# A change to a kernel

A Trainium2 kernel in Tile. Each change is traced through the code before it is run; then its result is given, and at the end why.

## The inputs

From the reference program:

~~~python
D_MODEL = 1024
BATCH = 1
SEQ = 512
DEPTH = 2
EPS = 1e-6
CONV_WIDTH = 3
A_HEADS = 8
A_HEAD_DIM = 64
A_WIDTH = A_HEADS * A_HEAD_DIM
POOL_WINDOWS = (2, 4, 8, 16)
B_GROUPS = len(POOL_WINDOWS)
B_GROUP_DIM = 128
B_WIDTH = B_GROUPS * B_GROUP_DIM
EVEN_IN = 3 * A_WIDTH + B_WIDTH
EVEN_MIX = A_WIDTH + B_WIDTH
CHUNK = 128
C_HEADS = 8
C_HEAD_DIM = 128
C_WIDTH = C_HEADS * C_HEAD_DIM
D_FF = 2816
N_EVEN = (DEPTH + 1) // 2
N_ODD = DEPTH // 2
kernel_name = "hybrid_conv_pool_sgu_trunk"
_drawn_inputs = setup_inputs
def setup_inputs(seed: int = 0) -> dict:
    key = jax.random.key(seed)
    ks = jax.random.split(key, 20)
    f32 = jnp.float32
    nrm = lambda k, shape, s: jax.random.normal(k, shape, f32) * s
    return {
        "x": nrm(ks[0], (BATCH, SEQ, D_MODEL), 1.0),
        "norm_mix": 1.0 + nrm(ks[1], (DEPTH, D_MODEL), 0.05),
        "norm_ffn": 1.0 + nrm(ks[2], (DEPTH, D_MODEL), 0.05),
        "final_norm": 1.0 + nrm(ks[3], (D_MODEL,), 0.05),
        "w_in_even": nrm(ks[4], (N_EVEN, D_MODEL, EVEN_IN), D_MODEL ** -0.5),
        "conv_a": nrm(ks[5], (N_EVEN, CONV_WIDTH, A_WIDTH), CONV_WIDTH ** -0.5),
        "w_pool": nrm(ks[6], (N_EVEN, B_GROUPS, B_GROUP_DIM, B_GROUP_DIM), B_GROUP_DIM ** -0.5),
        "pool_scale": 1.0 + nrm(ks[7], (N_EVEN, B_WIDTH), 0.1),
        "w_out_even": nrm(ks[8], (N_EVEN, EVEN_MIX, D_MODEL), EVEN_MIX ** -0.5),
        "w_in_odd": nrm(ks[9], (N_ODD, D_MODEL, 2 * C_WIDTH), D_MODEL ** -0.5),
        "sgu_norm": 1.0 + nrm(ks[10], (N_ODD, C_WIDTH), 0.05),
        "w_spatial": nrm(ks[11], (N_ODD, C_HEADS, CHUNK, CHUNK), CHUNK ** -0.5),
        "b_spatial": 1.0 + nrm(ks[12], (N_ODD, C_HEADS, CHUNK), 0.05),
        "w_out_odd": nrm(ks[13], (N_ODD, C_WIDTH, D_MODEL), C_WIDTH ** -0.5),
        "w_ffn_gate": nrm(ks[14], (DEPTH, D_MODEL, D_FF), D_MODEL ** -0.5),
        "w_ffn_up": nrm(ks[15], (DEPTH, D_MODEL, D_FF), D_MODEL ** -0.5),
        "conv_ffn": nrm(ks[16], (DEPTH, CONV_WIDTH, D_FF), CONV_WIDTH ** -0.5),
        "b_conv_ffn": nrm(ks[17], (DEPTH, D_FF), 0.02),
        "w_ffn_down": nrm(ks[18], (DEPTH, D_FF, D_MODEL), D_FF ** -0.5),
    }
def setup_inputs(seed=0):
    import zlib
    import numpy as np
    out = dict(_drawn_inputs(seed))
    spreads = {}
    factors = {'sgu_norm': 4.152, 'b_spatial': 2.868, 'b_conv_ffn': 5.152}
    for name, (base, spread) in spreads.items():
        noise = np.random.default_rng([zlib.crc32(name.encode()), seed]).standard_normal(out[name].shape)
        drawn = base * np.exp(spread * noise) if base else spread * noise
        out[name] = __import__('jax').numpy.asarray(drawn.astype(out[name].dtype))
    for name, factor in factors.items():
        out[name] = (out[name] * factor).astype(out[name].dtype)
    return out
~~~

## The kernel

This version passes the check below. Parts that the changes do not touch are left out, as marked.

~~~python
from contextlib import ExitStack
import concourse.bass as bass
import concourse.tile as tile
from concourse import mybir
from concourse._compat import with_exitstack
from concourse.masks import make_identity
F32 = mybir.dt.float32
F32R = mybir.dt.float32r
BF16 = mybir.dt.bfloat16
AF = mybir.ActivationFunctionType
ALU = mybir.AluOpType
PSUM = bass.MemoryType.PSUM
P = 128
D = 1024
S = 512
NK = D // P
NT = S // P
FF = 2816
NF = FF // P
EPS = 1e-6
WINDOWS = (2, 4, 8, 16)
PAD = 16
WARM = 8
LINE = 64
@with_exitstack
def tile_trunk(ctx: ExitStack, tc: tile.TileContext, x, norm_mix, norm_ffn, final_norm,
# ... lines 27 to 32 left out
    cp = ctx.enter_context(tc.tile_pool(name="cp", bufs=1))
    wp = ctx.enter_context(tc.tile_pool(name="wp", bufs=1))
    tp = ctx.enter_context(tc.tile_pool(name="tp", bufs=2))
    ps_mm = ctx.enter_context(tc.tile_pool(name="ps_mm", bufs=7, space=PSUM))
    ps_aux = ctx.enter_context(tc.tile_pool(name="ps_aux", bufs=1, space=PSUM))
    def mm_bank(name):
        return ps_mm.tile([P, 512], F32, tag="mm", name=name)
    def aux_bank(name):
        return ps_aux.tile([P, 512], F32, tag="aux", name=name)
    idle = tp.tile([P, 512], BF16, tag="rstd", name="idle")
# ... lines 43 to 46 left out
    ident = cp.tile([P, P], F32, name="ident")
    make_identity(nc, ident)
    small = cp.tile([P, LINE], F32, name="small")
    ones = small[:, :1]
    nc.gpsimd.memset(ones, 1.0)
    def params0():
        return params("0", [
            ("ca", conv_rows(conv_a[0]), 12), ("psc", rows_of(pool_scale[0]), 4),
            ("ffn", rows_of(norm_ffn[0]), NK), ("cf", conv_rows(conv_ffn[0]), 3 * NF),
            ("bf", rows_of(b_conv_ffn[0]), NF)])
    def params1():
        return params("1", [
            ("mix", rows_of(norm_mix[1]), NK), ("bsp", b_spatial[0], NK),
            ("ffn", rows_of(norm_ffn[1]), NK), ("cf", conv_rows(conv_ffn[1]), 3 * NF),
            ("bf", rows_of(b_conv_ffn[1]), NF)])
    inorder = tc.keep_in_program_order
# ... lines 63 to 67 left out
    def params(layer, rows_, queue=nc.sync):
        rows = sum(n for _, _, n in rows_)
        pk = cp.tile([P, P], F32, tag="pk", bufs=1, name=f"pk{layer}")
        at, views = 0, {}
# ... lines 72 to 75 left out
        ps = aux_bank(f"prm_ps{layer}")
        nc.tensor.transpose(ps[:, :rows], pk[:rows, :], ident[:rows, :rows])
        sb = cp.tile([P, P], F32, tag="prm0" if layer == "0" else "prm1", name=f"prm{layer}")
        nc.vector.tensor_copy(sb[:, :rows], ps[:, :rows])
        def col(key, i):
            return sb[:, views[key] + i : views[key] + i + 1]
        return col
    def rows_of(ap):
        return ap.rearrange("(r p) -> r p", p=P)
    def conv_rows(ap):
        return ap.rearrange("w (r p) -> (w r) p", p=P)
    def fetch(src, a, b, name):
        raw = wp.tile([P, a, b], F32, tag="raw", bufs=4, name=f"raw_{name}")
        nc.sync.dma_start(raw, src)
        return raw, a, b, name
    def weights(src, a, b, name):
        return parts(*fetch(src, a, b, name))
    def summed(raw, a, b, name):
        hi = wp.tile([P, a, b], F32R, tag="whi", bufs=6, name=f"whi_{name}")
        lo = wp.tile([P, a, b], F32R, tag="wlo", bufs=6, name=f"wlo_{name}")
        nc.scalar.activation(lo, raw, AF.Copy, scale=-1.0)
        nc.gpsimd.dma_start(lo, raw, accum_op=ALU.add)
        nc.scalar.activation(hi, raw, AF.Copy)
        return hi, lo
    def parts(raw, a, b, name):
        hi = wp.tile([P, a, b], F32R, tag="whi", bufs=6, name=f"whi_{name}")
        lo = wp.tile([P, a, b], F32R, tag="wlo", bufs=6, name=f"wlo_{name}")
        nc.scalar.activation(hi, raw, AF.Copy)
        nc.vector.tensor_tensor(lo, raw, hi.bitcast(F32), ALU.subtract)
        return hi, lo
    def mm3(ps, lhs, rhs, start, stop):
        nc.tensor.matmul(ps, lhs[0], rhs[0], start=start, stop=False)
        nc.tensor.matmul(ps, lhs[0], rhs[1], start=False, stop=False)
        nc.tensor.matmul(ps, lhs[1], rhs[0], start=False, stop=stop)
    def group(name, outs, ks, lhs, rhs, tail, on_done, before=None, at_end=None):
        banks = {}
        head = max(0, len(ks) - tail)
        order = [(i, j) for i in range(head) for j in outs]
        order += [(i, j) for j in outs for i in range(head, len(ks))]
        at = -1
        for i, j in order:
            if i > at and before is not None:
                before(ks[i])
            at = max(at, i)
            if j not in banks:
                banks[j] = mm_bank(f"{name}_{j}")
            mm3(banks[j], lhs(ks[i], j), rhs(ks[i], j), i == 0, i == len(ks) - 1)
            if i == len(ks) - 1 and at_end is None:
                on_done(j, banks[j])
        if at_end is not None:
            at_end()
            for j in outs:
                on_done(j, banks[j])
    h = [cp.tile([P, S], F32, tag=f"h{k}", name=f"h{k}") for k in range(NK)]
    hg = [(cp.tile([P, S], F32R, name=f"hgh{k}"), cp.tile([P, S], F32R, name=f"hgl{k}"))
          for k in range(NK)]
    def hg_k(k):
        return hg[k][0], hg[k][1]
    class Norm:
        def __init__(self, name, gain, apart=False):
            self.name, self.gain, self.n, self.apart = name, gain, 0, apart
            self.ssq = tp.tile([P, S], F32, tag="ssq", bufs=1, name=f"ssq_{name}")
        def add(self, k):
            g = self.gain(k)
            nc.scalar.activation(hg[k][0], h[k], AF.Copy, scale=g)
            nc.vector.scalar_tensor_tensor(hg[k][1], h[k], g, hg[k][0].bitcast(F32),
                                           op0=ALU.mult, op1=ALU.subtract)
            self.square(k)
        def square(self, k, order=lambda ins: ins):
            if self.n == 0:
                order(nc.scalar.activation(self.ssq, h[k], AF.Square))
            elif self.n == NK - 1 and self.apart:
                self.last = tp.tile([P, S], F32, tag="rstd", name=f"last_{self.name}")
                order(nc.scalar.activation(self.last, h[k], AF.Square))
            else:
                sq = tp.tile([P, S], F32, tag="sq", name=f"sq_{self.name}{k}")
                order(nc.scalar.activation(sq, h[k], AF.Square))
                nc.gpsimd.tensor_tensor(self.ssq, self.ssq, sq, ALU.add)
            self.n += 1
        def rstd_tokens(self):
            ps = aux_bank(f"sst_{self.name}")
            for t in range(NT):
                ts_ = slice(t * P, (t + 1) * P)
                nc.tensor.matmul(ps[:, t : t + 1], self.ssq[:, ts_], ones, start=True, stop=False)
                nc.tensor.matmul(ps[:, t : t + 1], self.last[:, ts_], ones, start=False, stop=True)
            self.cols = inv_sqrt_cols(ps[:, :NT], NT, f"{self.name}t")
        def rstd_spread(self):
            ps = aux_bank(f"ssr_{self.name}")
            for t in range(NT):
                nc.tensor.transpose(ps[:, t * P : (t + 1) * P],
                                    self.cols[:, t : t + 1].to_broadcast([P, P]), ident)
            r = tp.tile([P, S], F32, tag="rstd", name=f"rstd_{self.name}")
            nc.scalar.copy(r, ps)
            return r
        def rstd_cols(self):
            ps = aux_bank(f"ssc_{self.name}")
            for t in range(NT):
                nc.tensor.matmul(ps[:, t : t + 1], self.ssq[:, t * P : (t + 1) * P],
                                 ones, start=True, stop=True)
            return inv_sqrt_cols(ps[:, :NT], NT, f"{self.name}c")
    def work(key, n, name):
        if n == S:
            return tp.tile([P, S], F32, tag="sq", name=f"{key}_{name}")
        return tp.tile([P, LINE], F32, tag=key, bufs=1, name=f"{key}_{name}")[:, :n]
    def newton(ms, n, name, r):
        sd = work("sd", n, name)
        nc.scalar.activation(sd, ms, AF.Sqrt)
        nc.vector.reciprocal(r, sd)
        nc.vector.tensor_tensor(ms, ms, r, ALU.mult)
        nc.vector.scalar_tensor_tensor(ms, ms, -0.5, r, op0=ALU.mult, op1=ALU.mult)
    def inv_sqrt(r, ss, n, name):
        ms = work("ms", n, name)
        nc.vector.tensor_scalar(ms, ss, 1.0 / D, EPS, op0=ALU.mult, op1=ALU.add)
        newton(ms, n, name, r)
        nc.vector.scalar_tensor_tensor(r, ms, 1.5, r, op0=ALU.add, op1=ALU.mult)
    def inv_sqrt_cols(ss, n, name):
        r = tp.tile([P, LINE], F32, tag="rc", name=f"rc_{name}")[:, :n]
        inv_sqrt(r, ss, n, name)
        return r
    def split(pool, src, name, scale=1.0, tag="a", bufs=None):
        hi = pool.tile([P, S], F32R, tag=f"{tag}hi", bufs=bufs, name=f"{name}_hi")
        lo = pool.tile([P, S], F32R, tag=f"{tag}lo", bufs=bufs, name=f"{name}_lo")
        nc.scalar.activation(hi, src, AF.Copy, scale=scale)
        if isinstance(scale, float):
            nc.vector.tensor_tensor(lo, src, hi.bitcast(F32), ALU.subtract)
        else:
            nc.vector.scalar_tensor_tensor(lo, src, scale, hi.bitcast(F32),
                                           op0=ALU.mult, op1=ALU.subtract)
        return hi, lo
    def conv3(dst, src, w0, w1, w2):
        nc.vector.tensor_scalar_mul(dst, src[:, 0:S], w0)
        nc.vector.scalar_tensor_tensor(dst, src[:, 1 : S + 1], w1, dst, op0=ALU.mult, op1=ALU.add)
        nc.vector.scalar_tensor_tensor(dst, src[:, 2 : S + 2], w2, dst, op0=ALU.mult, op1=ALU.add)
    NPADDED = 3
    ROW = S + PAD
    rows3 = cp.tile([P, NPADDED * ROW + PAD], F32, name="rows3")
# ... lines 212 to 215 left out
    def padded_tile():
        turn[0] += 1
        return padded[turn[0] % NPADDED]
    def project(name, w, acts, ks, norm, before=None):
        for gi in range(2):
            c0 = gi * 512
            chunks = {}
            for i in range(0, len(ks), 2):
# ... lines 224 to 227 left out
                chunks[k0], chunks[k0 + 1] = (hi, lo, 0), (hi, lo, 1)
            def lhs(k, j):
                hi, lo, n = chunks[k]
                cs = slice(j * P, (j + 1) * P)
                return hi[:, n, cs], lo[:, n, cs]
            def done(j, ps):
                k = gi * 4 + j
                nc.vector.tensor_tensor(h[k], ps, h[k], ALU.add)
                if norm is not None:
                    norm.add(k)
# ... lines 238 to 240 left out
    def in_fetch(name, w, c0, k, n):
        return fetch(w[k * P : (k + n) * P, c0 : c0 + 512].rearrange("(k p) c -> p k c", p=P),
                     n, 512, f"{name}_{k}")
    def in_parts(chunks, k, raw):
        hi, lo = parts(*raw)
        for i in range(raw[1]):
            chunks[k + i] = hi[:, i, :], lo[:, i, :]
    def in_group(name, w, c0, lhs_is_weight, on_done, tail, chunks=None, before=None):
        if chunks is None:
            chunks = {}
            for k in range(0, NK, 2):
                in_parts(chunks, k, in_fetch(name, w, c0, k, 2))
        def wt(k, j):
            cs = slice(j * P, (j + 1) * P)
            return chunks[k][0][:, cs], chunks[k][1][:, cs]
        def wt_wide(k, j):
            return chunks[k]
        def tokens(k, j):
            cs = slice(j * P, (j + 1) * P)
            return hg[k][0][:, cs], hg[k][1][:, cs]
# ... lines 261 to 264 left out
    def mixer0():
        nonlocal prm0
        w = w_in_even[0]
        with tc.tile_pool(name="m0", bufs=1) as mp:
# ... lines 269 to 272 left out
            def load(k, n):
                t = mp.tile([P, NT, n * P], F32, tag="four", bufs=5, name=f"xt{k}")
                nc.sync.dma_start(
                    t, x[:, k * P : (k + n) * P].rearrange("(t p) d -> p t d", p=P))
                for i in range(n):
                    xt[k + i] = t[:, :, i * P : (i + 1) * P]
                raws[k] = in_fetch("z", w, 1536, k, n)
# ... lines 280 to 282 left out
            def turn(k):
# ... lines 284 to 286 left out
                if k in raws:
                    raw, a, b, name = raws.pop(k)
                    hi = wp.tile([P, a, b], F32R, tag="whi", bufs=6, name=f"whi_{name}")
                    lo = wp.tile([P, a, b], F32R, tag="wlo", bufs=6, name=f"wlo_{name}")
# ... lines 291 to 303 left out
            def ahead(k):
                for i in (0, 1) if k == 0 else (k + 1,):
                    if i < NK:
                        turn(i)
            W = S + PAD
# ... lines 309 to 312 left out
            def z_copy(g, ps):
                zs[g] = mp.tile([P, S + LINE], F32, tag="z", bufs=2, name=f"z{g}")[:, :W]
                nc.gpsimd.memset(zs[g][:, :PAD], 0.0)
                nc.scalar.copy(zs[g][:, PAD:], ps)
            def z_done(g, ps):
                if g == 0:
                    norm.rstd_tokens()
                elif g == 2:
                    rstd[0] = norm.rstd_spread()
                    z_pool(0)
                    z_pool(1)
                z_copy(g, ps)
                if g > 1:
                    z_pool(g)
            def z_pool(g):
# ... lines 328 to 330 left out
                while step < win:
                    s2 = mp.tile([P, S + LINE], F32, tag="zs", bufs=3, name=f"zs{g}_{step}")[:, :W]
# ... lines 333 to 336 left out
                pl = mp.tile([P, S], F32, tag="pl", bufs=2, name=f"pl{g}")
# ... lines 338 to 345 left out
            wpl = mp.tile([P, 4, P], F32, name="wpl")
            nc.sync.dma_start(wpl, w_pool[0].rearrange("g c d -> c g d"))
            wpl_hi = mp.tile([P, 4, P], F32R, name="wpl_hi")
            wpl_lo = mp.tile([P, 4, P], F32R, name="wpl_lo")
# ... lines 350 to 352 left out
            def c_done(j, ps):
                if j % 2 == 0:
                    ac["pair"] = mp.tile([P, 2, S], F32, tag="four", bufs=5, name=f"ac{j}")
                t = ac["pair"][:, j % 2, :]
                nc.vector.tensor_tensor(t, ps, rstd[0], ALU.mult)
                nc.gpsimd.tensor_tensor(t, t, rstd[0], ALU.mult)
                ac[j] = t
            in_group("ac", w, 512, True, c_done, 4)
            cv = {}
            def v_done(j, ps):
                p = padded_tile()
                nc.vector.tensor_tensor(p[:, 2:], ps, ac[j], ALU.mult)
                if j % 2 == 0:
                    cv["pair"] = mp.tile([P, 2, S], F32, tag="four", bufs=5, name=f"cv{j}")
                t = cv["pair"][:, j % 2, :]
                conv3(t, p, *(prm0("ca", 4 * i + j) for i in range(3)))
                nc.gpsimd.tensor_tensor(t, t, rstd[0], ALU.mult)
                cv[j] = t
# ... lines 371 to 375 left out
            def b_done(j, ps):
                nc.vector.tensor_tensor(cv[j], ps, cv[j], ALU.mult)
                mix[j] = split(mp, cv[j], f"ya{j}", tag="mix", bufs=8)
# ... lines 379 to 382 left out
    PARTS = (((0, 2), 0, 2), ((4,), 2, 6), ((6, 8), 6, 10), ((10, 12), 10, 14),
             ((14, 16), 14, 18), ((18, 20), 18, 22))
    HALF = S // 2
    NP = NK // 2
    PAIRS = [k for i in range(NP) for k in (i, i + NP)]
    def ffn_weights(layer, f, order):
        cs = slice(f * P, (f + 2) * P)
        return {(key, half): fetch(
            (w_ffn_gate if key == "g" else w_ffn_up)[layer][half * 512 : (half + 1) * 512, cs]
            .rearrange("(k p) c -> p k c", p=P), 4, 256, f"{key}{layer}_{f}_{half}")
            for key, half in order}
    class Ffn:
        def __init__(self, layer, prm, norm, ap, sums, kept=()):
            self.layer, self.prm, self.ap, self.acts = layer, prm, ap, {}
            self.norm, self.sums = norm, sums
            self.t23, self.t41 = {}, {}
            self.rows, self.kept = {}, kept
        def conv(self, t, ft):
            ap, prm, n = self.ap, self.prm, f"{self.layer}_{ft}"
            c = tp.tile([P, S], F32, tag="sq", name=f"c{n}")
            nc.scalar.activation(c, t[:, 0:S], AF.Copy, scale=prm("cf", ft))
            for i in (1, 2):
                nc.vector.scalar_tensor_tensor(c, t[:, i : S + i], prm("cf", i * NF + ft), c,
                                               op0=ALU.mult, op1=ALU.add)
            return c
        def silu(self, c, ft):
            f = ft - ft % 2
            if f not in self.rows:
                self.rows[f] = self.ap.tile([P, 2, S], F32, tag="s", bufs=3,
                                            name=f"s{self.layer}_{f}")
            s = self.rows[f][:, ft % 2, :]
            nc.scalar.activation(s, c, AF.Silu, bias=self.prm("bf", ft))
            return s
        def act(self, ft, s):
            if ft not in self.kept:
                self.acts[ft] = split(self.ap, s, f"a{self.layer}_{ft}", tag="a",
                                      bufs=4 if self.layer == 0 else 3)
        def pair_weights(self, f, order, by_dma=""):
            ch = {}
            for key, half in order:
                name = f"{key}{self.layer}_{f}_{half}"
                raw = wp.tile([P, 4, 2 * P], F32, tag="raw", bufs=4, name=f"raw_{name}")
                w = (w_ffn_gate if key == "g" else w_ffn_up)[self.layer][:, f * P : (f + 2) * P]
                w = w.rearrange("(h k p) c -> p h k c", h=2, p=P)
                for h_ in range(2):
                    nc.sync.dma_start(raw.rearrange("p (k h) c -> p h k c", h=2)[:, h_],
                                      w[:, h_, 2 * half : 2 * half + 2])
                ch[key, half] = (summed if key in by_dma else parts)(raw, 4, 2 * P, name)
            return ch
        def direct(self, f, normed, sets, ch, before=lambda i, j: None):
            layer = self.layer
            banks = {}
# ... lines 435 to 461 left out
        def normalize(self, kp):
            n, r = f"{self.layer}_{kp}", self.r
            x = self.ap.tile([P, 2, S], F32, tag="sum", bufs=3, name=f"x{n}")
            for i, k in enumerate((kp, kp + NP)):
                nc.vector.scalar_tensor_tensor(x[:, i, :], h[k], self.prm("ffn", k), r,
                                               op0=ALU.mult, op1=ALU.mult)
            def halves(dst, src):
                nc.scalar.activation(dst[0], src, AF.Copy)
                nc.vector.tensor_tensor(dst[1], src, dst[0].bitcast(F32), ALU.subtract)
# ... lines 471 to 474 left out
            t = self.ap.tile([P, 4, HALF], F32, tag="sum", bufs=3, name=f"t{n}")
# ... lines 476 to 480 left out
            t41 = self.ap.tile([P, 2, 2, HALF], F32R, name=f"t41_{n}")
# ... lines 482 to 489 left out
        def moving(self, product, kp):
            if product in (1, 2, 3):
                k = kp if product == 1 else kp + NP
                c = slice(HALF, S) if product == 3 else slice(0, HALF)
                return hg[k][0][:, c], hg[k][1][:, c]
            if product in (6, 7):
                return tuple(t[:, product - 6, :] for t in self.t23[kp])
            return tuple(t[:, {4: 0, 5: 1}[product], :] for t in self.t41[kp])
        BANK = {1: "a", 6: "a", 7: "a", 4: "a", 5: "e", 3: "e", 2: "b"}
        def multiply(self, banks, name, product, weights_):
            at = self.BANK[product]
            first = at not in banks
            if first:
                banks[at] = mm_bank(f"{name}{at}")
            ps = banks[at][:, :HALF]
            hi, lo = weights_
            for kp in range(NP):
                b_hi, b_lo = self.moving(product, kp)
                a_hi, a_lo = hi[:, kp, :], lo[:, kp, :]
                for l, r, end in ((a_hi, b_hi, False), (a_hi, b_lo, False),
                                  (a_lo, b_hi, kp == NP - 1)):
                    nc.tensor.matmul(ps, l, r, start=first, stop=end, skip_group_check=True)
                    first = False
            return ps
        def unit(self, name):
            return [wp.tile([P, 2, 4, P], F32R, tag=f"w{x}", bufs=6, name=f"w{x}_{name}")
                    for x in ("hi", "lo")]
        def halves(self, hi, lo, src):
            nc.scalar.activation(hi, src, AF.Copy)
            nc.vector.tensor_tensor(lo, src, hi.bitcast(F32), ALU.subtract)
        def both(self, f):
# ... lines 521 to 523 left out
            def put(key, product, hi_lo, i):
                stat[key, product] = hi_lo[0][:, i], hi_lo[1][:, i]
# ... lines 526 to 529 left out
            for key in "gu":
                r0, r1 = raws[key, 0][0], raws[key, 1][0]
                s12, s34 = (ap.tile([P, 2, 4, P], F32, tag="sum", bufs=3, name=f"{x}{key}_{n}")
# ... lines 533 to 550 left out
            kept = ap.tile([P, 3, HALF], F32, tag="kept", bufs=1, name=f"kept{n}")
# ... lines 552 to 580 left out
            nc.vector.tensor_tensor(s[1][:, HALF:], kept[:, 2, :], s[1][:, HALF:], ALU.mult)
            nc.vector.tensor_tensor(s[1][:, :HALF], pending["u", 4], s[1][:, :HALF], ALU.mult)
            self.act(f + 1, s[1])
            s0 = s[0].rearrange("p (a b) -> p a b", a=2)
            nc.vector.tensor_tensor(s0, kept[:, :2, :], s0, ALU.mult)
            self.act(f, s[0])
        def seven(self, f):
            layer, ap, n = self.layer, self.ap, f"{self.layer}_{f}"
            raws = ffn_weights(layer, f, [(key, half) for key in "ug" for half in range(2)])
            r0, r1 = raws["u", 0][0], raws["u", 1][0]
            stat = {}
            def pair(name):
                return self.unit(f"{name}_{n}")
            halves = self.halves
            def put(product, hi_lo, i):
                stat[product] = hi_lo[0][:, i], hi_lo[1][:, i]
# ... lines 597 to 600 left out
            s23 = ap.tile([P, 2, 4, P], F32, tag="sum", bufs=3, name=f"s23_{n}")
            s14 = ap.tile([P, 2, 4, P], F32, tag="sum", bufs=3, name=f"s14_{n}")
# ... lines 603 to 619 left out
            banks = {}
            def multiply(product):
                return self.multiply(banks, f"u{n}", product, stat[product])
            def gates(half):
                for k in PAIRS[half * 4 : half * 4 + 4]:
                    for j in range(2):
                        if j not in banks:
                            banks[j] = mm_bank(f"g{j}{n}")
                        hi, lo = gate[k // 4]
                        c = slice(j * P, (j + 1) * P)
                        mm3(banks[j], (hi[:, k % 4, c], lo[:, k % 4, c]), hg_k(k),
                            k == PAIRS[0], k == PAIRS[-1])
            kept = ap.tile([P, 3, HALF], F32, tag="kept", bufs=1, name=f"kept{n}")
            def keep(i, ps):
                nc.scalar.copy(kept[:, i, :], ps)
            def add(i, ps):
                nc.vector.tensor_tensor(kept[:, i, :], ps, kept[:, i, :], ALU.add)
            keep(0, multiply(1))
            gates(0)
            keep(1, multiply(6))
            gates(1)
            c, s = [], []
# ... lines 642 to 645 left out
            keep(2, multiply(7))
            for j in range(2):
                s.append(self.silu(c[j], f + j))
            ps = multiply(5)
            p2 = multiply(2)
            add(2, ps)
            add(0, p2)
            ps = multiply(4)
            nc.vector.tensor_tensor(s[1][:, HALF:], kept[:, 2, :], s[1][:, HALF:], ALU.mult)
            nc.vector.tensor_tensor(s[1][:, :HALF], ps, s[1][:, :HALF], ALU.mult)
            self.act(f + 1, s[1])
            add(1, multiply(3))
            s0 = s[0].rearrange("p (a b) -> p a b", a=2)
            nc.vector.tensor_tensor(s0, kept[:, :2, :], s0, ALU.mult)
            self.act(f, s[0])
        def hidden(self, f, before=lambda i, j: None):
            if f == 0:
                def first(i, j):
                    before(i, j)
                    if (i, j) == (1, 0):
                        self.norm.rstd_tokens()
                    elif (i, j) == (2, 2):
                        self.r = self.norm.rstd_spread()
                ch = self.pair_weights(0, [("g", 0), ("u", 0), ("g", 1), ("u", 1)])
                rest = self.direct(0, False, (range(4),), ch, first)
                self.ch = self.pair_weights(2, [("g", 0), ("g", 1), ("u", 0), ("u", 1)], "g")
                for kp in range(NP):
                    self.normalize(kp)
                rest()
            elif f == 2:
                self.direct(2, True, ((0, 1), (2, 3)), self.ch)()
            elif f % 4 == 2 or f == 4:
                self.both(f)
            else:
                self.seven(f)
    def ffn0(norm):
        nonlocal prm1
        with tc.tile_pool(name="f0", bufs=1) as ap:
            def sums(kp):
                return [ap.tile([P, 2, HALF], F32R, name=f"t23{i}_{kp}") for i in "hl"]
            ffn = Ffn(0, prm0, norm, ap, sums)
            nxt = None
            for groups, a, b in PARTS:
                for f in groups:
                    ffn.hidden(f)
                if b == NF:
                    prm1 = params1()
                    nxt = Norm("m1", lambda k: prm1("mix", k))
                project(f"d0_{a}", w_ffn_down[0], ffn.acts, list(range(a, b)), nxt)
            return nxt
    def mixer1(norm):
        w = w_in_odd[0]
        with tc.tile_pool(name="m1", bufs=1) as mp:
            g_bc = mp.tile([P, 1, D], F32, name="g_bc")
            nc.scalar.dma_start(g_bc, sgu_norm.rearrange("(o l) d -> o l d", o=1)
                                .to_broadcast([P, 1, D]))
            ws = mp.tile([P, NK, P], F32, tag="v", bufs=4, name="ws")
# ... lines 703 to 705 left out
            wsT_hi = mp.tile([P, NK, P], F32R, name="wsT_hi")
            wsT_lo = mp.tile([P, NK, P], F32R, name="wsT_lo")
# ... lines 708 to 717 left out
            def r_of(t):
                if not rcol:
                    rcol.append(norm.rstd_cols())
                return rcol[0][:, t : t + 1]
            v = [mp.tile([P, D], F32, tag="v", bufs=4, name=f"v{t}") for t in range(NT)]
            ssv = mp.tile([P, 4, PAD], F32, name="ssv")[:, :, :NT]
            def v_done(half):
                def done(t, ps):
                    dst = v[t][:, half * 512 : (half + 1) * 512]
                    nc.scalar.activation(dst, ps, AF.Gelu, scale=r_of(t))
                    sq = tp.tile([P, S], F32, tag="sq", name=f"sqv{half}_{t}")
                    nc.scalar.activation(sq, dst, AF.Square, accum_out=ssv[:, half, t : t + 1])
                return done
# ... lines 731 to 735 left out
            for half in range(2):
                hi = mp.tile([P, NT, S], F32R, tag="vn", bufs=4, name=f"vnh{half}")
                lo = mp.tile([P, NT, S], F32R, tag="vn", bufs=4, name=f"vnl{half}")
# ... lines 739 to 746 left out
            def u_done(half):
                u[half] = mp.tile([P, NT, S], F32, tag="u", bufs=2, name=f"u{half}")
                def done(t, ps):
                    nc.scalar.activation(u[half][:, t, :], ps, AF.Gelu, scale=r_of(t))
                return done
            def by_chunk(ap):
                return ap.rearrange("p (n c) -> p n c", c=P)
            def spatial(j):
                ps = mm_bank(f"sp{j}")
                cs = slice(j % 4 * P, (j % 4 + 1) * P)
                mm3(ps, (wsT_hi[:, j, :], wsT_lo[:, j, :]),
                    (vn[j // 4][0][:, :, cs], vn[j // 4][1][:, :, cs]), True, True)
                if j % 2 == 0:
                    gt["pair"] = mp.tile([P, 2, S], F32, tag="v", bufs=4, name=f"gt{j}")
                g = by_chunk(gt["pair"][:, j % 2, :])
                nc.vector.tensor_tensor(
                    g, by_chunk(ps),
                    g_bc[:, :, j * P : (j + 1) * P].to_broadcast([P, NT, P]), ALU.mult)
                gt[j] = g
            def gated(j):
                nc.vector.scalar_tensor_tensor(
                    gt[j], gt[j], prm1("bsp", j), u[j // 4][:, :, j % 4 * P : (j % 4 + 1) * P],
                    op0=ALU.add, op1=ALU.mult)
            def turned(j):
                half, i = j // 4, j % 4
                if i == 0:
                    mix["t", half] = [mp.tile([P, 4, S], F32R, tag="vn", bufs=4,
                                              name=f"mx{half}_{n}") for n in range(2)]
                ps = mm_bank(f"mT{j}")
                for t in range(NT):
                    nc.tensor.transpose(ps[:, t * P : (t + 1) * P], gt[j][:, t, :], ident)
                hi, lo = (x[:, i, :] for x in mix["t", half])
                nc.scalar.activation(hi, ps, AF.Copy)
                nc.vector.tensor_tensor(lo, ps, hi.bitcast(F32), ALU.subtract)
                mix[j] = hi, lo
# ... lines 782 to 786 left out
            def first_half(k):
                if 2 <= k < 6:
                    turned(k - 2)
# ... lines 790 to 792 left out
            def second_half(k):
                if 1 <= k < 4:
                    for j in ((4,), (5,), (6, 7))[k - 1]:
                        turned(j)
# ... lines 797 to 799 left out
    def ffn1(norm):
        with tc.tile_pool(name="f1", bufs=1) as ap:
            def sums(kp):
                return [cp.tile([P, 2, HALF], F32R, tag=f"h{k}", name=f"t23_{k}")
                        for k in (kp, kp + NP)]
            ffn = Ffn(1, prm1, norm, ap, sums, range(2, 18))
            acts = ffn.acts
            y_all = ap.tile([P, NT, D], F32, name="y")
            y = [y_all[:, t, :] for t in range(NT)]
            ssf = ap.tile([P, NT, PAD], F32, name="ssf")[:, :, :2]
            def turn_residual(t, half):
                ps = mm_bank(f"hT{t}_{half}")
                for i in range(4):
                    nc.tensor.transpose(ps[:, i * P : (i + 1) * P],
                                        h[half * 4 + i][:, t * P : (t + 1) * P], ident)
                nc.scalar.copy(y[t][:, half * 512 : (half + 1) * 512], ps)
            def before(i, j):
                if i < 2:
                    turn_residual(j, i)
            def down(a):
                g1, g2 = ffn.rows[a], ffn.rows[a + 2]
                name = f"dn{a}"
                def part(src, n, order=inorder):
                    hi = ap.tile([P, 2, HALF], F32R, tag="ahi", bufs=3, name=f"hi{n}_{a}")
                    lo = ap.tile([P, 2, HALF], F32R, tag="alo", bufs=3, name=f"lo{n}_{a}")
                    order(nc.scalar.activation(hi, src, AF.Copy))
                    order(nc.vector.tensor_tensor(lo, src, hi.bitcast(F32), ALU.subtract))
                    stat[n] = hi, lo
                def block(r, c):
                    rows = slice((a + 2 * r) * P, (a + 2 * r + 2) * P)
                    return fetch(w_ffn_down[1][rows, c * 512 : (c + 1) * 512]
                                 .rearrange("(k p) c -> p k c", p=P), 2, 512, f"{name}_{r}{c}")
                def minus(dst, x, y_, order=inorder):
                    order(nc.vector.tensor_tensor(dst, x, y_, ALU.subtract))
                def free(ins):
                    return ins
                a11, a21 = g1[:, :, :HALF], g1[:, :, HALF:]
                a12, a22 = g2[:, :, :HALF], g2[:, :, HALF:]
                b11, b21, b12, b22 = block(0, 0), block(1, 0), block(0, 1), block(1, 1)
                mov, stat, banks = {}, {}, {}
                def multiply(product, at, half, c):
                    (hi, lo), (whi, wlo) = stat[product], mov[product]
                    for i in range(2):
                        first = (at, i) not in banks
                        if first:
                            banks[at, i] = mm_bank(f"{name}{at}{i}")
                        ps = banks[at, i]
                        ts_ = slice(i * P, (i + 1) * P)
                        for k in range(2):
                            for l, r, end in ((hi, whi, False), (hi, wlo, False),
                                              (lo, whi, k == 1)):
                                nc.tensor.matmul(ps, l[:, k, ts_], r[:, k, :], start=first,
                                                 stop=end, skip_group_check=True)
                                first = False
                        dst = y[2 * half + i][:, c * 512 : (c + 1) * 512]
                        inorder(nc.vector.tensor_tensor(dst, ps, dst, ALU.add))
                mov[1] = parts(*b11)
                part(a11, 1, free)
                mov[2] = parts(*b21)
                t1, t4, t3 = b11[0], b21[0], b12[0]
                minus(t1, b12[0], b11[0], free)
                t2 = ap.tile([P, 2, 512], F32, tag="sum", bufs=3, name=f"t2_{a}")
                minus(t2, b22[0], t1, free)
                mov[6] = summed(t2, 2, 512, f"{name}_t2")
                mov[5] = summed(t1, 2, 512, f"{name}_t1")
                minus(t3, b22[0], b12[0], free)
                mov[7] = summed(t3, 2, 512, f"{name}_t3")
                minus(t4, b21[0], t2, free)
                s1, s2 = (tp.tile([P, 2, HALF], F32, tag="rstd", name=f"as{i}_{a}")
                          for i in range(2))
                part(a12, 2)
                inorder(nc.vector.tensor_tensor(s1, a21, a22, ALU.add))
                minus(s2, s1, a11)
                part(s2, 6)
                multiply(1, "a", 0, 0)
                part(s1, 5)
                minus(s1, a11, a21)
                multiply(2, "b", 0, 0)
                part(s1, 7)
                mov[3] = parts(*b22)
                multiply(6, "a", 0, 1)
                minus(s2, a12, s2)
                part(s2, 3)
                multiply(5, "e", 1, 1)
                part(a22, 4)
                mov[4] = summed(t4, 2, 512, f"{name}_t4")
                multiply(7, "a", 1, 1)
                multiply(3, "e", 0, 1)
                multiply(4, "a", 1, 0)
            for groups, a, b in PARTS:
                for f in groups:
                    ffn.hidden(f, before=before)
                last = b == NF
                if a in (2, 6, 10, 14):
                    down(a)
                    continue
                if last:
                    fin = wp.tile([P, D], F32, tag="raw", bufs=4, name="fin")
# ... lines 898 to 902 left out
                for ft in range(a, b):
                    ch[ft] = weights(w_ffn_down[1][ft * P : (ft + 1) * P, :]
                                     .rearrange("(k p) c -> p k c", p=P), 1, D, f"dn1_{ft}")
                def lhs(ft, j):
                    ts_ = slice((j // 2) * P, (j // 2 + 1) * P)
                    return acts[ft][0][:, ts_], acts[ft][1][:, ts_]
                def rhs(ft, j):
                    c = slice((j % 2) * 512, (j % 2 + 1) * 512)
                    return ch[ft][0][:, 0, c], ch[ft][1][:, 0, c]
                yf = {}
                def done(j, ps):
# ... lines 914 to 918 left out
                    sq = tp.tile([P, S], F32, tag="sq", name=f"sqf{j}")
                    ss = ssf[:, t, half : half + 1]
                    nc.scalar.activation(sq, dst, AF.Square, accum_out=ss)
                    if half == 0:
                        yf["pair"] = ap.tile([P, 2, S], F32, tag="s", bufs=3, name=f"yf{j}")
                    yf[half] = yf["pair"][:, half, :]
                    nc.vector.tensor_tensor(yf[half], dst, fin[:, half * 512 : (half + 1) * 512],
                                            ALU.mult)
                    if half == 0:
                        nc.vector.tensor_scalar(ss, ss, 1.0 / D, EPS, op0=ALU.mult, op1=ALU.add)
                        return
                    ms = ssf[:, t, 0:1]
                    nc.vector.scalar_tensor_tensor(ms, ss, 1.0 / D, ms, op0=ALU.mult, op1=ALU.add)
                    r = tp.tile([P, LINE], F32, tag="rc", name=f"rc_fin{t}")[:, :1]
# ... lines 933 to 940 left out
    def group8(name, ks, lhs, rhs, tail, on_done):
        banks = {}
        head = max(0, len(ks) - tail)
        order = [(i, j) for i in range(head) for j in range(8)]
        order += [(i, j) for j in range(8) for i in range(head, len(ks))]
        for i, j in order:
            if j not in banks:
                banks[j] = mm_bank(f"{name}_{j}") if j < 7 else aux_bank(f"{name}_{j}")
            mm3(banks[j], lhs(ks[i], j), rhs(ks[i], j), i == 0, i == len(ks) - 1)
            if i == len(ks) - 1:
                on_done(j, banks[j])
    n = mixer0()
# ... lines 953 to 955 left out
_INS = ["x", "norm_mix", "norm_ffn", "final_norm", "w_in_even", "conv_a", "w_pool", "pool_scale",
        "w_out_even", "w_in_odd", "sgu_norm", "w_spatial", "b_spatial", "w_out_odd", "w_ffn_gate",
        "w_ffn_up", "conv_ffn", "b_conv_ffn", "w_ffn_down"]
_OUTS = [((1, 512, 1024), "float32")]
def kernel(**inputs):
# ... lines 961 to 967 left out
    for name in _INS:
        a = _np.ascontiguousarray(inputs[name])
        arrays[f"in_{name}_dram"] = a
        args.append(nc.dram_tensor(f"in_{name}_dram", a.shape, _mybir.dt.from_np(a.dtype),
                                   kind="ExternalInput").ap())
    for i, (shape, dtype) in enumerate(_OUTS):
        dt = _mybir.dt.from_np(_np.dtype(dtype))
        args.append(nc.dram_tensor(f"out_{i}_dram", shape, dt, kind="ExternalOutput").ap())
# ... lines 976 to 980 left out
~~~

## The check

Each version is built for the chip and then run in the instruction-level simulator with its race detector on. The run must end, and the outputs must be finite and agree with the reference within bounds. A version can fail by a data race, a semaphore race, a deadlock, NaN or inf, wrong values, a read of memory that it has not written, or a refusal by the build. The simulator fills memory that was never written with NaN and refuses most reads of bytes that still belong to an earlier tile. Tile gives a tile its slot at its first write; tiles of one tag take their slots in the order in which the code first writes them, while other ready work may be reordered; a deadlock over slots is found when the kernel is built. The race detector takes semaphore waits and drains, with what follows from them, as order. Queue order serves between TensorE's matmuls and transposes, except in the row-tile case below; on another engine it does not order a compute instruction's write after an earlier compute instruction's read, whatever the distance. It also counts as data races, when nothing orders them, two engines on one PSUM bank and 32-partition quadrant, reads included; two matmuls from different row tiles of one tiling mode into one bank and quadrant; and two Pool instructions in which different Q7 cores both read or both write the same 16 partitions, the cores being counted from each operand's start partition. A wait on an engine's compute instruction covers its earlier compute instructions. Most reads of SBUF or PSUM bytes last written under another tensor's name are refused, padding included.

## Change 1, to the kernel above

~~~diff
--- before.py
+++ after.py
@@ -103,8 +103,8 @@
         nc.scalar.activation(hi, raw, AF.Copy)
         nc.vector.tensor_tensor(lo, raw, hi.bitcast(F32), ALU.subtract)
         return hi, lo
-    def mm3(ps, lhs, rhs, start, stop):
-        nc.tensor.matmul(ps, lhs[0], rhs[0], start=start, stop=False)
+    def mm3(ps, lhs, rhs, start, stop, order=lambda ins: ins):
+        order(nc.tensor.matmul(ps, lhs[0], rhs[0], start=start, stop=False))
         nc.tensor.matmul(ps, lhs[0], rhs[1], start=False, stop=False)
         nc.tensor.matmul(ps, lhs[1], rhs[0], start=False, stop=stop)
     def group(name, outs, ks, lhs, rhs, tail, on_done, before=None, at_end=None):
@@ -402,19 +402,26 @@
             c = tp.tile([P, S], F32, tag="sq", name=f"c{n}")
             nc.scalar.activation(c, t[:, 0:S], AF.Copy, scale=prm("cf", ft))
             for i in (1, 2):
-                nc.vector.scalar_tensor_tensor(c, t[:, i : S + i], prm("cf", i * NF + ft), c,
-                                               op0=ALU.mult, op1=ALU.add)
+                self.convolved = nc.vector.scalar_tensor_tensor(
+                    c, t[:, i : S + i], prm("cf", i * NF + ft), c, op0=ALU.mult, op1=ALU.add)
             return c
         def silu(self, c, ft):
             f = ft - ft % 2
             if f not in self.rows:
-                self.rows[f] = self.ap.tile([P, 2, S], F32, tag="s", bufs=3,
+                self.rows[f] = self.ap.tile([P, 2, S], F32, tag="s",
+                                            bufs=4 if self.layer else 3,
                                             name=f"s{self.layer}_{f}")
             s = self.rows[f][:, ft % 2, :]
             nc.scalar.activation(s, c, AF.Silu, bias=self.prm("bf", ft))
             return s
         def act(self, ft, s):
-            if ft not in self.kept:
+            if ft == NF - 2 and self.kept:
+                both = self.ap.tile([P, 2, S], F32R, tag="sum", bufs=3, name="a_last")
+                self.acts[ft] = both[:, 0, :], both[:, 1, :]
+                nc.scalar.activation(both[:, 0, :], s, AF.Copy)
+                nc.vector.tensor_tensor(both[:, 1, :], s, both[:, 0, :].bitcast(F32),
+                                        ALU.subtract)
+            elif ft not in self.kept:
                 self.acts[ft] = split(self.ap, s, f"a{self.layer}_{ft}", tag="a",
                                       bufs=4 if self.layer == 0 else 3)
         def pair_weights(self, f, order, by_dma=""):
@@ -584,7 +591,7 @@
             s0 = s[0].rearrange("p (a b) -> p a b", a=2)
             nc.vector.tensor_tensor(s0, kept[:, :2, :], s0, ALU.mult)
             self.act(f, s[0])
-        def seven(self, f):
+        def seven(self, f, steps=None):
             layer, ap, n = self.layer, self.ap, f"{self.layer}_{f}"
             raws = ffn_weights(layer, f, [(key, half) for key in "ug" for half in range(2)])
             r0, r1 = raws["u", 0][0], raws["u", 1][0]
@@ -634,22 +641,32 @@
                 nc.scalar.copy(kept[:, i, :], ps)
             def add(i, ps):
                 nc.vector.tensor_tensor(kept[:, i, :], ps, kept[:, i, :], ALU.add)
+            def step():
+                if steps is not None:
+                    next(steps)
             keep(0, multiply(1))
+            step()
             gates(0)
+            step()
             keep(1, multiply(6))
             gates(1)
+            step()
             c, s = [], []
             for j in range(2):
                 t = padded_tile()
                 nc.scalar.copy(t[:, 2:], banks[j])
                 c.append(self.conv(t, f + j))
+            step()
             keep(2, multiply(7))
             for j in range(2):
                 s.append(self.silu(c[j], f + j))
+            step()
             ps = multiply(5)
+            step()
             p2 = multiply(2)
             add(2, ps)
             add(0, p2)
+            step()
             ps = multiply(4)
             nc.vector.tensor_tensor(s[1][:, HALF:], kept[:, 2, :], s[1][:, HALF:], ALU.mult)
             nc.vector.tensor_tensor(s[1][:, :HALF], ps, s[1][:, :HALF], ALU.mult)
@@ -658,7 +675,8 @@
             s0 = s[0].rearrange("p (a b) -> p a b", a=2)
             nc.vector.tensor_tensor(s0, kept[:, :2, :], s0, ALU.mult)
             self.act(f, s[0])
-        def hidden(self, f, before=lambda i, j: None):
+            step()
+        def hidden(self, f, before=lambda i, j: None, steps=None):
             if f == 0:
                 def first(i, j):
                     before(i, j)
@@ -677,7 +695,7 @@
             elif f % 4 == 2 or f == 4:
                 self.both(f)
             else:
-                self.seven(f)
+                self.seven(f, steps)
     def ffn0(norm):
         nonlocal prm1
         with tc.tile_pool(name="f0", bufs=1) as ap:
@@ -816,27 +834,24 @@
             def before(i, j):
                 if i < 2:
                     turn_residual(j, i)
+            def minus(dst, x, y_):
+                nc.vector.tensor_tensor(dst, x, y_, ALU.subtract)
+            def part(a, src, n):
+                hi = ap.tile([P, 2, HALF], F32R, tag="ahi", bufs=3, name=f"hi{n}_{a}")
+                lo = ap.tile([P, 2, HALF], F32R, tag="alo", bufs=3, name=f"lo{n}_{a}")
+                nc.scalar.activation(hi, src, AF.Copy)
+                nc.vector.tensor_tensor(lo, src, hi.bitcast(F32), ALU.subtract)
+                return hi, lo
             def down(a):
+                name = f"dn{a}"
                 g1, g2 = ffn.rows[a], ffn.rows[a + 2]
-                name = f"dn{a}"
-                def part(src, n, order=inorder):
-                    hi = ap.tile([P, 2, HALF], F32R, tag="ahi", bufs=3, name=f"hi{n}_{a}")
-                    lo = ap.tile([P, 2, HALF], F32R, tag="alo", bufs=3, name=f"lo{n}_{a}")
-                    order(nc.scalar.activation(hi, src, AF.Copy))
-                    order(nc.vector.tensor_tensor(lo, src, hi.bitcast(F32), ALU.subtract))
-                    stat[n] = hi, lo
+                a11, a21 = g1[:, :, :HALF], g1[:, :, HALF:]
+                a12, a22 = g2[:, :, :HALF], g2[:, :, HALF:]
+                mov, stat, banks = {}, {}, {}
                 def block(r, c):
                     rows = slice((a + 2 * r) * P, (a + 2 * r + 2) * P)
                     return fetch(w_ffn_down[1][rows, c * 512 : (c + 1) * 512]
                                  .rearrange("(k p) c -> p k c", p=P), 2, 512, f"{name}_{r}{c}")
-                def minus(dst, x, y_, order=inorder):
-                    order(nc.vector.tensor_tensor(dst, x, y_, ALU.subtract))
-                def free(ins):
-                    return ins
-                a11, a21 = g1[:, :, :HALF], g1[:, :, HALF:]
-                a12, a22 = g2[:, :, :HALF], g2[:, :, HALF:]
-                b11, b21, b12, b22 = block(0, 0), block(1, 0), block(0, 1), block(1, 1)
-                mov, stat, banks = {}, {}, {}
                 def multiply(product, at, half, c):
                     (hi, lo), (whi, wlo) = stat[product], mov[product]
                     for i in range(2):
@@ -852,46 +867,60 @@
                                                  stop=end, skip_group_check=True)
                                 first = False
                         dst = y[2 * half + i][:, c * 512 : (c + 1) * 512]
-                        inorder(nc.vector.tensor_tensor(dst, ps, dst, ALU.add))
+                        nc.vector.tensor_tensor(dst, ps, dst, ALU.add)
+                def t_tile(i):
+                    return ap.tile([P, 2, 512], F32, tag="sum", bufs=3, name=f"t{i}_{a}")
+                b11, b12, b22, b21 = block(0, 0), block(0, 1), block(1, 1), block(1, 0)
                 mov[1] = parts(*b11)
-                part(a11, 1, free)
-                mov[2] = parts(*b21)
-                t1, t4, t3 = b11[0], b21[0], b12[0]
-                minus(t1, b12[0], b11[0], free)
-                t2 = ap.tile([P, 2, 512], F32, tag="sum", bufs=3, name=f"t2_{a}")
-                minus(t2, b22[0], t1, free)
-                mov[6] = summed(t2, 2, 512, f"{name}_t2")
-                mov[5] = summed(t1, 2, 512, f"{name}_t1")
-                minus(t3, b22[0], b12[0], free)
-                mov[7] = summed(t3, 2, 512, f"{name}_t3")
-                minus(t4, b21[0], t2, free)
+                stat[1] = part(a, a11, 1)
+                t1 = b11[0]
+                minus(t1, b12[0], b11[0])
                 s1, s2 = (tp.tile([P, 2, HALF], F32, tag="rstd", name=f"as{i}_{a}")
                           for i in range(2))
-                part(a12, 2)
-                inorder(nc.vector.tensor_tensor(s1, a21, a22, ALU.add))
+                nc.vector.tensor_tensor(s1, a21, a22, ALU.add)
                 minus(s2, s1, a11)
-                part(s2, 6)
+                yield
                 multiply(1, "a", 0, 0)
-                part(s1, 5)
+                stat[2] = part(a, a12, 2)
+                mov[2] = parts(*b21)
+                t2 = t_tile(2)
+                minus(t2, b22[0], t1)
+                yield
+                multiply(2, "b", 0, 0)
+                stat[6] = part(a, s2, 6)
+                mov[6] = parts(t2, 2, 512, f"{name}_t2")
+                yield
+                multiply(6, "a", 0, 1)
+                stat[5] = part(a, s1, 5)
+                mov[5] = parts(t1, 2, 512, f"{name}_t1")
+                t3 = t_tile(3)
+                minus(t3, b22[0], b12[0])
                 minus(s1, a11, a21)
-                multiply(2, "b", 0, 0)
-                part(s1, 7)
+                yield
+                multiply(5, "e", 1, 1)
+                stat[7] = part(a, s1, 7)
+                mov[7] = summed(t3, 2, 512, f"{name}_t3")
+                minus(s2, a12, s2)
+                yield
+                multiply(7, "a", 1, 1)
+                stat[3] = part(a, s2, 3)
                 mov[3] = parts(*b22)
-                multiply(6, "a", 0, 1)
-                minus(s2, a12, s2)
-                part(s2, 3)
-                multiply(5, "e", 1, 1)
-                part(a22, 4)
+                t4 = t_tile(4)
+                minus(t4, b21[0], t2)
+                yield
+                multiply(3, "e", 0, 1)
+                stat[4] = part(a, a22, 4)
                 mov[4] = summed(t4, 2, 512, f"{name}_t4")
-                multiply(7, "a", 1, 1)
-                multiply(3, "e", 0, 1)
+                yield
                 multiply(4, "a", 1, 0)
-            for groups, a, b in PARTS:
+                yield
+            for groups, a, b in (((0, 2, 4), 0, 2), ((6, 8), 2, 6), ((10, 12), 6, 10),
+                                 ((14, 16), 10, 14), ((18, 20), 14, 18), ((), 18, 22)):
                 for f in groups:
-                    ffn.hidden(f, before=before)
+                    steps = down(a) if f > 6 and f % 4 == 0 else None
+                    ffn.hidden(f, before=before, steps=steps)
                 last = b == NF
                 if a in (2, 6, 10, 14):
-                    down(a)
                     continue
                 if last:
                     fin = wp.tile([P, D], F32, tag="raw", bufs=4, name="fin")
@@ -920,7 +949,7 @@
                     ss = ssf[:, t, half : half + 1]
                     nc.scalar.activation(sq, dst, AF.Square, accum_out=ss)
                     if half == 0:
-                        yf["pair"] = ap.tile([P, 2, S], F32, tag="s", bufs=3, name=f"yf{j}")
+                        yf["pair"] = ap.tile([P, 2, S], F32, tag="s", bufs=4, name=f"yf{j}")
                     yf[half] = yf["pair"][:, half, :]
                     nc.vector.tensor_tensor(yf[half], dst, fin[:, half * 512 : (half + 1) * 512],
                                             ALU.mult)
@@ -946,7 +975,7 @@
         for i, j in order:
             if j not in banks:
                 banks[j] = mm_bank(f"{name}_{j}") if j < 7 else aux_bank(f"{name}_{j}")
-            mm3(banks[j], lhs(ks[i], j), rhs(ks[i], j), i == 0, i == len(ks) - 1)
+            mm3(banks[j], lhs(ks[i], j), rhs(ks[i], j), i == 0, i == len(ks) - 1, inorder)
             if i == len(ks) - 1:
                 on_done(j, banks[j])
     n = mixer0()
~~~

### Trace

1. The hunks, in the diff's order.
 - `mm3` gains `order`, wrapped around its first matmul.
 - `conv` stores its last instruction in `self.convolved`.
 - `silu` takes tag "s" with 4 slots in layer 1.
 - `act` puts ft 20 of layer 1 into one [P,2,512] F32R tile of tag "sum".
 - `seven` gains `steps` and eight `step()` calls; `hidden` passes `steps` on.
 - `part` and `minus` move outside `down`. `down` becomes a generator, without `inorder`, and t3 and t4 get "sum" tiles of their own.
 - The part loop is regrouped, `yf` takes "s" with 4 slots, and `group8` passes `inorder`.

2. Does a `next` run past the generator's end? `seven` calls `step()` after keep(0), gates(0), gates(1), the convs, the silus, multiply(5), add(0, p2) and the last act: eight. `down` yields after the first `minus(s2, ...)`, t2, mov[6], the second s1, the second s2, t4, mov[4] and multiply(4): eight. No StopIteration is raised and no product is lost.

3. Which `down` runs where? `f > 6 and f % 4 == 0` gives f = 8, 12, 16, 20, all sent to `seven`, with a = 2, 6, 10, 14. Their rows are (2,4), (6,8), (10,12), (14,16), each finished by an earlier `hidden`. Part (0,2) now has hidden(4) before its projection, and hidden(4) writes only kept rows. All of rows 2 to 17 are covered once, and 18..21 go through the last projection.

4. Algebra, in new order: t1 = b12-b11, t2 = b22-t1, t3 = b22-b12, t4 = b21-t2; s1 = a21+a22, s2 = s1-a11, then s1 = a11-a21 and s2 = a12-s2. Could an in-place write reach an operand too early? mov[1] is taken before t1 overwrites b11; stat[5] before s1 changes; stat[6] before s2 changes; b12 is no longer overwritten. Products run 1,2,6,5,7,3,4 as in the old text, with the same banks and destinations. The values agree.

5. PSUM tag "mm", 7 banks. `seven` holds a, g0, g1; the second resume adds a0, a1 for `down` (5), and the third adds b0, b1 (7). b0, b1 end with their adds into y, and g0, g1 with the copies to padded tiles. Then e0, e1 make a, a0, a1, e0, e1 (5); the ffn's e makes 6 and its b makes 7. That b ends at `add(0, p2)`. The peak is exactly seven and every reuse waits only on evacuations traced earlier. Each accumulating group owns its bank, so no `start=True` clears another's bits; the Trainium skill's PSUM page says such a clear spans the bank.

6. Tag "raw", 4 slots: `seven` fetches four, then `down` fetches four at its first resume. The u raws feed the sums and the g raws the gate parts; those conversions are partly left out, but the use in gates(0) and gates(1) needs none of the new tiles. `down`'s raws end at step six (b22 at mov[3], b21 at t4), and the next fetch comes in a later `hidden`. No cycle appears.

7. Tags "whi" and "wlo", 6 slots: suppose `seven` fills all six with weights. Does mov[1], traced before gates(0), lock the build? gates(0) and multiply(6) do not need mov[1], so they may be scheduled while its first write waits, and gate[0] then frees a slot. Afterwards mov[2] needs gate[1] or mov[1] to end, and multiply(1) precedes it. Each mov is followed by its product, so the chain goes forward.

8. Tags "ahi" and "alo", 3 slots. At f = 20, acts 18 and 19 stay live for the last projection, leaving one slot. In `down` each part comes after the preceding product, so one slot serves stat[1] through stat[4]. Here is the tight place: act(21) is traced before the eighth resume, whose multiply(4) ends stat[4]. Does multiply(4) need act(21)? Its operands are stat[4], mov[4], banks a0/a1 and y; none depends on act(21). The first-write order holds (stat[4], then act 21), and multiply(4), being ready work, may pass the waiting split. act(20) uses "sum" and takes no fourth slot here. This closes without a cycle.

9. Tag "sum", 3 slots: s23 and s14 end by s14's conversion; t2 lasts to t4, t3 to mov[7], t4 to mov[4]. At most three are live. a_last comes after t4's first write, takes one freed by t2 or t3, and lives to the end. Its halves are written by ScalarE and VectorE as F32R before the matmuls read them, with shapes [P,512] fitting `lhs`; no unwritten bytes are read.

10. Tag "s", 4 slots: at f = 8, rows 2, 4, 6, 8 are live and row 8 takes row 0's slot, which was freed by the splits and no longer needed. At f = 12 row 12 takes row 4's slot, freed once down(2) is done. At f = 20 the four are 14, 16, 18, 20. The `yf` pairs then reuse slots whose readers, in down(14) and acts, precede them. "rstd" keeps s1, s2 in two slots, as the old text did, and no printed line of `seven` uses that tag.

11. Space in ffn1, bytes per partition from printed tiles.
 - cp: h 16384, hg 32768, ident 512, small 256, pk 512, prm 1024, rows3 6400, so 57856.
 - wp: 65536.
 - tp: rstd 4096, sq 4096, ssq 2048, sd and ms 512, rc 512, so 11264.
 - f1: sum 12288, s 16384, ahi and alo 12288, t41 16384, y 16384, ssf 256, kept 3072, so 77056.
 - Total 211712. The Trainium skill's SBUF page leaves 224 - 16 = about 208 KiB.
 It fits by about 1,100 bytes. Tiles first named in left-out lines of `both` or `done` could narrow this, which remains a risk.

12. Does `inorder` on `group8` make a cycle? Its definition is in left-out lines. It marks only the first matmul of each triple, in the order the loop writes them; operands are weights and acts traced earlier, seven mm banks plus aux cover j = 0..7, and `done` evacuates forward. Removing `inorder` from `down` drops an order; the dependences through y, s1, s2 and the banks remain tracked by tile, accumulate DMA in `summed` included.

13. Ranking: no certain fault was found. A build refusal for space is the main possibility, then a slot cycle. The riskiest new access is act(21)'s write into the last "ahi" slot, closed by `multiply(4, "a", 1, 0)` needing nothing from it. The forecast is a pass.

Verdict before the run: it passes the check (chance of passing: 77 in 100).

### Result

The version passed the check. It also gave the right result on a Trainium2 chip.

## Why change 1 passed

A near version deadlocked:

~~~text
DeadlockException: Deadlock detected!
Tile a1_20_hi_8934 (needed by I-8936, InstActivation from kernel.py::198) is waiting for a slot of tag 'ahi' of pool 'f1' (bufs=3); all of that tag's slots are held by a1_18_hi_8557, a1_19_hi_8552, a1_21_hi_8916.
If the tiles on a line above must be live at the same time, raise bufs= for their tag or give some of them another tag.
  line 999, in kernel: with _tile.TileContext(nc) as tc:
~~~

From that version to this one:

~~~diff
--- before.py
+++ after.py
@@ -416,5 +416,11 @@
             return s
         def act(self, ft, s):
-            if ft not in self.kept:
+            if ft == NF - 2 and self.kept:
+                both = self.ap.tile([P, 2, S], F32R, tag="sum", bufs=3, name="a_last")
+                self.acts[ft] = both[:, 0, :], both[:, 1, :]
+                nc.scalar.activation(both[:, 0, :], s, AF.Copy)
+                nc.vector.tensor_tensor(both[:, 1, :], s, both[:, 0, :].bitcast(F32),
+                                        ALU.subtract)
+            elif ft not in self.kept:
                 self.acts[ft] = split(self.ap, s, f"a{self.layer}_{ft}", tag="a",
                                       bufs=4 if self.layer == 0 else 3)
@@ -887,5 +893,5 @@
                 multiply(6, "a", 0, 1)
                 stat[5] = part(a, s1, 5)
-                mov[5] = summed(t1, 2, 512, f"{name}_t1")
+                mov[5] = parts(t1, 2, 512, f"{name}_t1")
                 t3 = t_tile(3)
                 minus(t3, b22[0], b12[0])
~~~

The tight place is tag "ahi" of pool `f1`, with three slots in layer 1, when `seven(20)` finishes. `self.act(f + 1, s[1])` runs before `self.act(f, s[0])`, so act 21 comes before act 20.

The near version's build message gives the rule: `a1_20_hi_8934` waits for a slot while `a1_18_hi_8557`, `a1_19_hi_8552` and `a1_21_hi_8916` hold all three. Those three wait for the last projection, which also reads act 20.

Here `if ft == NF - 2 and self.kept:` sends act 20 to one F32R tile of tag "sum", and both halves are written there before `lhs` reads them. Only 18, 19 and 21 then need "ahi" and "alo". Act 21's slot comes from `stat[4]`, which ends at `multiply(4, "a", 1, 0)`; that product needs neither act 20 nor 21. "sum" has room because t2's last reader is `minus(t4, b21[0], t2)` and t3's is `mov[7]`, both before `a_last`.

The kernel before this change also had three slots for four acts. Likely act 18 was released early there. The call with its `tail` is left out, and what `tc.keep_in_program_order` does is not printed, so why this release did not come in the near version cannot be shown. The other changed line, for `mov[5]`, takes no "ahi" slot.

The trace in hindsight. Step 8 decided it: it counted 18 and 19 as live and saw that act 20 "takes no fourth slot here", which is the near version's failure avoided; step 9 added the "sum" room.

Step 6 is false in "the next fetch comes in a later `hidden`": at f = 20 no `hidden` follows, and the next printed "raw" tiles are `fin` and those of `weights` in the last part.

Step 7 is false in "gate[0] then frees a slot" after gates(0) and multiply(6). `PAIRS` runs 0, 4, 1, 5, 2, 6, 3, 7, so gates(0) and gates(1) each read both `gate[0]` and `gate[1]`, and neither ends before gates(1). As gates(1) does not need mov[1] either, the conclusion can still stand.

Step 12 is false in "Its definition is in left-out lines": `inorder = tc.keep_in_program_order` is printed, and only what that method does is not.

Steps 6, 7, 11 and 12 leaned on lines or behaviour that are not printed. The result settles their doubts: the build found room in SBUF, no slot cycle in "raw" or "whi", and none from `inorder` in `group8`. The run also settles the seven-bank count as workable.

To carry over. When acts are live together until one projection, count them against the tag's slots in the order written, and check that whatever frees the last slot does not need the tile that waits for it.
